# A change to a kernel

A Trainium2 kernel in raw Bass. Each change is traced through the code before it is run; then its result is given, and at the end why.

## The inputs

From the reference program:

~~~python
D_MODEL = 1024
BATCH = 1
SEQ = 512
DEPTH = 2
CHUNK = 64
N_MEM = 256
SB_HEADS = 8
SB_HEAD_DIM = 64
SB_WIDTH = SB_HEADS * SB_HEAD_DIM
SB_BLOCK = 128
CV_WIDTH = D_MODEL // 2
CV_KERNEL = 31
SC_WIDTH = D_MODEL // 2
SC_KERNEL = 3
N_BRANCH = 3
OFF_SB = 0
OFF_CV = OFF_SB + 3 * SB_WIDTH
OFF_SC = OFF_CV + 2 * CV_WIDTH
OFF_GATE = OFF_SC + 3 * SC_WIDTH
IN_WIDTH = OFF_GATE + N_BRANCH * D_MODEL
XA_HEADS = 4
XA_HEAD_DIM = D_MODEL // XA_HEADS
PEER_HEADS = 8
N_KEYS = 128
N_EXPERTS = N_KEYS * N_KEYS
PEER_KEY_DIM = 128
PEER_TOPK = 16
PEER_BLOCK = 128
kernel_name = "hybrid_sb_conformer_shortconv_peer_block"
_drawn_inputs = setup_inputs
def setup_inputs(seed: int = 0) -> dict:
    key = jax.random.key(seed)
    ks = jax.random.split(key, 24)
    f32 = jnp.float32
    nrm = lambda k, shape, s: jax.random.normal(k, shape, f32) * s
    gain = lambda k, shape: 1.0 + 0.01 * jax.random.normal(k, shape, f32)
    L, D = DEPTH, D_MODEL
    return {
        "x": jax.random.normal(ks[0], (BATCH, SEQ, D), f32),
        "mem": jax.random.normal(ks[1], (BATCH, N_MEM, D), f32),
        "norm_mix_g": gain(ks[2], (L, D)),
        "w_in": nrm(ks[3], (L, D, IN_WIDTH), D ** -0.5),
        "conv_dw_w": nrm(ks[4], (L, CV_KERNEL, CV_WIDTH), CV_KERNEL ** -0.5),
        "conv_dw_b": nrm(ks[5], (L, CV_WIDTH), 0.01),
        "conv_ln_g": gain(ks[6], (L, CV_WIDTH)),
        "conv_ln_b": nrm(ks[7], (L, CV_WIDTH), 0.01),
        "sc_w": nrm(ks[8], (L, SC_KERNEL, SC_WIDTH), SC_KERNEL ** -0.5),
        "w_branch": nrm(ks[9], (L, N_BRANCH, SB_WIDTH, D), SB_WIDTH ** -0.5),
        "b_gate": nrm(ks[10], (L, N_BRANCH * D), 0.01),
        "w_out": nrm(ks[11], (L, D, D), D ** -0.5),
        "norm_xa_g": gain(ks[12], (L, D)),
        "norm_mem_g": gain(ks[13], (L, D)),
        "xa_wq": nrm(ks[14], (L, D, D), D ** -0.5),
        "xa_wkv": nrm(ks[15], (L, D, 2 * D), D ** -0.5),
        "xa_wo": nrm(ks[16], (L, D, D), D ** -0.5),
        "norm_ffn_g": gain(ks[17], (L, D)),
        "peer_wq": nrm(ks[18], (L, D, PEER_HEADS * 2 * PEER_KEY_DIM), D ** -0.5),
        "peer_keys": nrm(ks[19], (L, PEER_HEADS, 2, N_KEYS, PEER_KEY_DIM), PEER_KEY_DIM ** -0.5),
        "peer_u": nrm(ks[20], (L, N_EXPERTS, D), D ** -0.5),
        "peer_v": nrm(ks[21], (L, N_EXPERTS, D), PEER_HEADS ** -0.5),
        "final_g": gain(ks[22], (D,)),
    }
def setup_inputs(seed=0):
    import zlib
    import numpy as np
    out = dict(_drawn_inputs(seed))
    spreads = {}
    factors = {'conv_ln_g': 3.082,
     'conv_ln_b': 3.306,
     'b_gate': 3.616,
     'norm_xa_g': 5.547,
     'norm_mem_g': 4.755,
     'final_g': 31.926,
     'norm_ffn_g': 3.615}
    for name, (base, spread) in spreads.items():
        noise = np.random.default_rng([zlib.crc32(name.encode()), seed]).standard_normal(out[name].shape)
        drawn = base * np.exp(spread * noise) if base else spread * noise
        out[name] = __import__('jax').numpy.asarray(drawn.astype(out[name].dtype))
    for name, factor in factors.items():
        out[name] = (out[name] * factor).astype(out[name].dtype)
    return out
~~~

## The kernel

This version passes the check below. Parts that the changes do not touch are left out, as marked.

~~~python
from contextlib import ExitStack
import concourse.bass as bass
from concourse import mybir
P = 128
T = 512
D = 1024
KC = D // P
LAYERS = 2
TB = T // P
N_MEM = 256
MB = N_MEM // P
SB_TILES = 4
SB_HEADS = 8
CV_TAPS = 31
SC_TAPS = 3
XA_HEADS = 4
XA_DH = D // XA_HEADS
PH = 8
LISTS = 2 * PH
NK = 128
TOPK = 16
SEL = PH * TOPK
NEG = -3.0e38
PAR, PAR_COLS = {}, 0
for _n, _c in (("mix_g", KC), ("xa_g", KC), ("mem_g", KC), ("ffn_g", KC), ("cw", SB_TILES * CV_TAPS),
               ("cb", SB_TILES), ("lng", SB_TILES), ("lnb", SB_TILES), ("scw", SB_TILES * SC_TAPS),
               ("bg", 3 * KC), ("fin_g", KC)):
    PAR[_n] = PAR_COLS
    PAR_COLS += _c
GT = P
DT = T - GT
DB = DT // P
FRONT = 12 + 8 + 12
BACK = 8 + 16 + 8 + 8 + 16
GATES = 3 * KC
PAIRS = NK // 2
FIRST = FRONT // 4 + KC + BACK // 4
GROUPS = P // 16
HALVES = 2 * GROUPS
LEAD = 11
BLOCK = HALVES + 1
EARLY = PAIRS
HELD = 2
STORED = EARLY - HELD
assert LEAD % 2 and LEAD + DB * BLOCK + 2 == EARLY
SELS_OF = (1, 1, 2)
SEL_EARLY = sum(SELS_OF) * HALVES
GB = 4
QUAD = 8
STEPS = 16
SELS = (SEL - SEL_EARLY) // (PAIRS // STEPS)
assert SEL_EARLY % GB == 0 and SELS % GB == 0
USES = FIRST + 4 * PAIRS // 4
G1 = FRONT // 4 + KC
FR = FRONT // 4 - 1
ROUNDED = [FR + KC - 1 + 8 + USES - FIRST] * 3 + [FR + 8 + USES - FIRST]
STREAM = 4 * PAIRS
HROWS = 16
ROUNDS = 2 * KC
F32 = mybir.dt.float32
F32R = mybir.dt.float32r
BF16 = mybir.dt.bfloat16
U32 = mybir.dt.uint32
ACT = mybir.ActivationFunctionType
ALU = mybir.AluOpType
AX = mybir.AxisListType
ZW = [T - P * sb for sb in range(TB)]
ZO = [0, 512, 1024, 896]
ZCOLS = sum(ZW)
CONSTS = ("ident", "ones", "negones", "tri", "iota", "negmask", "steps")
SEGS = ((0, 1, 16), (1, 2, 8), (3, 4, 4), (7, 8, 2), (15, 1, 1))
ROW_START = [16 * g + r * w for g, (_, n, w) in enumerate(SEGS) for r in range(n)]
CAND = sum(n * w for _, n, w in SEGS)
assert len(ROW_START) == TOPK and all((i + 1) * (w + 1) > TOPK for f, n, w in SEGS for i in range(f, f + n))
def build_trunk(nc, xT, memT, par_d, const_d, front_d, gates_d, branch_d, back_d, keys_d, expert_d, up_rows, down_rows, outT):
    gate_d = nc.dram_tensor("gate_table", (DB * GROUPS, P, NK, 16), F32, kind="Internal").ap()
    early_d = nc.dram_tensor("early_gelu", (2 * EARLY, P, DT), F32, kind="Internal").ap()
    ctx = ExitStack()
    with ctx:
        def sem(name):
            return ctx.enter_context(nc.semaphore(name))
        top = [(nc.sbuf_base + 63) // 64 * 64]
        def region(size):
            at = top[0]
            top[0] += (size + 31) // 32 * 32
            return at
        def place(name, at, shape, dt):
            return nc.alloc_sbuf_tensor_at(name, [P] + list(shape), dt, offset=at)
        SLOT = [0, 1024, 2048, 3072]
        RING = 3 * 1024 + 1536
        RAW = region(RING * 4)
        raw = place("raw", RAW, [RING], F32)
        WHI, WLO = region(RING * 4), region(RING * 4)
        whi = place("whi", WHI, [RING], F32R)
        wlo = place("wlo", WLO, [RING], F32R)
        TAIL = 4 * 1024 * 4
        early_odd = (place("early0", RAW + TAIL, [DT], F32), place("early1", WHI + TAIL, [DT], F32))
        selT = place("selT", WLO + TAIL, [3, P], F32)
        h = place("h", region(KC * T * 4), [KC, T], F32)
        XHI, XLO = region(KC * T * 4), region(KC * T * 4)
        xhi = place("xhi", XHI, [KC, T], F32R)
        xlo = place("xlo", XLO, [KC, T], F32R)
        xtok = place("xtok", XHI, [KC, T], F32)[:, :, 0:GT]
        acc = place("acc", XLO, [KC, T], F32)[:, :, 0:GT]
        E = region(24 * T * 4)
        bhi = place("bhi", E, [12, T], F32R)
        blo = place("blo", E + 12 * T * 4, [12, T], F32R)
        sp = place("sp", E + 4 * T * 4, [ZCOLS], F32)
        soft = place("soft", E + 16 * T * 4, [ZCOLS], F32)
        mhi = place("mhi", E + 8192, [KC, N_MEM], F32R)
        mlo = place("mlo", E + 16384, [KC, N_MEM], F32R)
        xvT = place("xvT", E + 24576, [KC, N_MEM], F32)
        xkT = place("xkT", E + 32768, [KC, N_MEM], F32)
        xv = place("xv", E + 40960, [MB, D], F32)
        ohi = place("ohi", E, [KC, T], F32R)
        olo = place("olo", E + 16384, [KC, T], F32R)
        F = region(16 * T * 4)
        qT = place("qT", F, [SB_TILES, T], F32)
        kT = place("kT", F + 8192, [SB_TILES, T], F32)
        vT = place("vT", F + 16384, [SB_TILES, T], F32)
        conv = place("conv", F + 16384, [SB_TILES, T], F32)
        vtok = place("vtok", F + 24576, [TB, T], F32)
        sc_c = place("sc_c", F, [T], F32)
        sc_o = place("sc_o", F + 2048, [T], F32)
        yt = place("yt", F + 8192, [2, T], F32)
        mghi = place("mghi", F, [KC, T], F32R)
        mglo = place("mglo", F + 16384, [KC, T], F32R)
        xqT = place("xqT", F, [KC, T], F32)
        prob = place("prob", F + 16384, [2, TB * N_MEM], F32)
        probT = place("probT", F + 24576, [MB, T], F32)
        S = E + 65536 + 4096
        gbuf = place("gbuf", E, [2, NK, 16], F32)
        cand = place("cand", E + 16384, [PH, CAND], F32)
        onehot2 = place("onehot2", E + 24576, [HROWS, NK], F32)
        gtile = (place("gtile0", S, [DB * GROUPS, QUAD, 16], F32), place("gtile1", E + 12288, [DB * GROUPS, QUAD, 16], F32))
        act_e = place("act_e", E + 24576, [2, 2, DT], F32)
        accd = place("accd", S, [DB, D], F32)
        ubuf = place("ubuf", E + 32768, [GB, KC, GT], F32)
        vbuf = place("vbuf", E + 49152, [GB, KC, GT], F32)
        keys = place("keys", E, [LISTS, NK], F32)
        gidx = place("gidx", E + 65536, [SEL], U32)
        gsel = place("gsel", E + 65536 + 512, [SEL], F32)
        weighted = place("weighted", E + 65536 + 1024, [2, DT], F32)
        early_even = (weighted[:, 0, :], weighted[:, 1, :])
        def early(i, m):
            return early_even[m] if i % 2 == 0 else early_odd[m][:, :]
        picks2 = (place("picks0", S, [SEL], F32), place("picks1", S + 512, [SEL], F32))
        rank = place("rank", S + 1024, [2, SEL], U32)
        eidx = place("eidx", S + 2048, [3, SEL], F32)
        vals = place("vals", S + 3584, [TB, LISTS, TOPK], F32)
        inds = place("inds", S + 7680, [TB, LISTS, 1 + TOPK], U32)
        eh = place("eh", E, [2, 2, DT], F32R)
        el = place("el", E + 2 * 2 * DT * 4, [2, 2, DT], F32R)
        const = place("const", region(6 * 512 + 128), [6 * P + 2 * TOPK], F32)
        shifts = place("shifts", region(32), [2], U32)
        four, fifteen = shifts[:, 0:1], shifts[:, 1:2]
# ... lines 157 to 160 left out
        SQ = region(4 * T * 4)
# ... lines 162 to 165 left out
        def share(dt0, b):
            return sg_first[:, :] if dt0 and b == 0 else sg[:, b, :]
        pqT = place("pqT", SQ, [2, T], F32)
        rest = place("rest", SQ + 2 * T * 4, [TB, NK], F32)
        UP = region(SB_TILES * (T + 30) * 4 + (T + 2) * 4)
# ... lines 171 to 178 left out
        ps = ctx.enter_context(nc.psum_tensor("ps", [P, 8, T], F32))
        def up_bank(i, m):
            return {0: 0, 1: 2, EARLY - 1: 0}.get(i, 4) + m
        def acc_bank(tb, half):
            return 2 + 2 * tb + half
        def dot_col(e):
            return small[:, 8 + e % GB:9 + e % GB]
        def gelu_col(e):
            return small[:, 12 + e % GB:13 + e % GB]
        def coef_col(e):
            return small[:, 16 + e % GB:17 + e % GB]
# ... lines 190 to 192 left out
        OUT_BANK = (0, 1, 2, 4, 6, 3, 5, 0)
        def cst(name, w=P):
            k = CONSTS.index(name) * P
            return const[:, k:k + w]
        def pc(name, k):
            k += PAR[name]
            return par[:, k:k + 1]
# ... lines 200 to 241 left out
        NORMS = 4 * KC
        zps = ps[:, 4:7, :].rearrange("p a b -> p (a b)")
        @block.sync
        def _(sp_):
# ... lines 246 to 248 left out
            def feed(s, L, use, row, src, width=1024):
                at = eng.snap(row)
                n = eng.snap(L * USES + use)
                eng.wait_ge(split[s], n)
                eng.dma_start(raw[:, SLOT[s]:SLOT[s] + width], src[at]).then_inc(loaded[s], 16)
            with eng.Fori(0, LAYERS) as L:
                lay = eng.snap(L * 1)
                eng.dma_start(par[:, :], par_d[lay]).then_inc(par_loaded, 16)
                with eng.Fori(0, FRONT // 4) as i:
                    for s in range(4):
                        feed(s, L, i, L * FRONT + i * 4 + s, front_d)
                with eng.Fori(0, KC) as i:
                    for s in range(3):
                        feed(s, L, i + FRONT // 4, L * GATES + i * 3 + s, gates_d)
                    feed(3, L, i + FRONT // 4, L * KC + i, branch_d, 1536)
                eng.wait_ge(conv_ready, (L + 1) * SB_TILES)
                eng.dma_start(mem[:, :, :], memT).then_inc(mem_loaded, 16)
                XB = (BACK - LISTS) // 4
                with eng.Fori(0, XB) as i:
                    for s in range(4):
                        feed(s, L, i + G1, L * BACK + i * 4 + s, back_d)
                for s in range(4):
                    feed(s, L, G1 + XB, L * BACK + (s + BACK - LISTS), back_d)
                lay = eng.snap(L * 1)
                eng.wait_ge(h_ready, (L + 1) * ROUNDS)
                eng.dma_start(keys[:, :, :], keys_d[lay]).then_inc(keys_loaded, 16)
                with eng.Fori(1, LISTS // 4) as i:
                    for s in range(4):
                        feed(s, L, i + (G1 + XB), L * BACK + i * 4 + (s + BACK - LISTS), back_d)
                def stream(n):
                    feed(n % 4, L, FIRST + n // 4, L * STREAM + n, expert_d)
                def store_early(i):
                    for m in range(2):
                        eng.wait_ge(early_ready[m], L * EARLY + (i + 1))
                        eng.dma_start(early_d[2 * (i + HELD) + m], early(i, m)).then_inc(early_stored[2 * (i % 2) + m], 16)
                def store_gates(y):
                    eng.wait_ge(g_copied, L * (DB * P // 4) + (4 * y + 4))
                    eng.dma_start(gate_d[y], gbuf[:, y % 2, :, :]).then_inc(g_stored[y % 2], 16)
                for n in range(4):
                    stream(n)
                for i in range(EARLY):
                    for m in range(2):
                        stream(2 * i + 4 + m)
                    b, k = divmod(i - LEAD - 3, BLOCK)
                    if i >= LEAD + 3 and k < HALVES and k % 2 == 0:
                        store_gates(b * GROUPS + k // 2)
                    if 1 <= i <= STORED:
                        store_early(i - 1)
                for s in range(4):
                    eng.wait_ge(early_stored[s], (L + 1) * (STORED // 2 * 16))
                eng.nop(nofuse=True)
                with eng.Fori(0, PAIRS // 2 - 1) as k:
                    for s in range(4):
                        feed(s, L, k + (FIRST + PAIRS // 2 + 1), L * STREAM + k * 4 + (2 * PAIRS + 4 + s), expert_d)
            eng.wait_ge(out_ready, KC)
            eng.dma_start(outT, h[:, :, :]).then_inc(out_stored, 16)
            eng.wait_ge(out_stored, 16)
        @block.gpsimd
        def _(pool):
            eng = nc.gpsimd
            def cut(s, L, use, width=1024):
                a, b = SLOT[s], SLOT[s] + width
                pool.wait_ge(loaded[s], (L * USES + use + 1) * 16)
                pool.wait_ge(used[s], L * USES + use)
                pool.nop(nofuse=True)
                eng.tensor_copy(whi[:, a:b], raw[:, a:b])
                pool.drain()
                eng.tensor_tensor(wlo[:, a:b], raw[:, a:b], whi[:, a:b].bitcast(F32), ALU.subtract).then_inc(split[s], 1)
            def low(s, L, count):
                a, b = SLOT[s], SLOT[s] + 1024
                pool.wait_ge(rounded[s], L * ROUNDED[s] + count)
                eng.tensor_tensor(wlo[:, a:b], raw[:, a:b], whi[:, a:b].bitcast(F32), ALU.subtract).then_inc(split[s], 1)
            def lows(L, n, done):
                with pool.Fori(0, n) as i:
                    for s in range(4):
                        low(s, L, i + (FR + (KC - 1 if s < 3 else 0) + done + 1))
            with pool.Fori(0, LAYERS) as L:
                def low_up(n):
                    low(n % 4, L, FR + (KC - 1 if n % 4 < 3 else 0) + 8 + n // 4 + 1)
                for s in range(4):
                    cut(s, L, L * 0)
                for s in range(3):
                    cut(s, L, FRONT // 4)
                cut(3, L, FRONT // 4, width=1536)
                with pool.Fori(1, KC) as i:
                    for s in range(3):
                        low(s, L, i + FR)
                    cut(3, L, i + FRONT // 4, width=1536)
                with pool.Fori(G1, G1 + 4) as i:
                    for s in range(4):
                        cut(s, L, i)
                lows(L, 5, 0)
                with pool.Fori(G1 + 9, G1 + 11) as i:
                    for s in range(4):
                        cut(s, L, i)
                lows(L, 6, 5)
                def up_row(e):
                    if e >= GB:
                        pool.wait_ge(dot_done, L * SEL + (e - GB + 1))
                    pool.nop(nofuse=True)
                    eng.indirect_dma_start(ubuf[:, e % GB, :, :].rearrange("p a b -> p (a b)"), None, up_rows,
                                           bass.IndirectOffsetOnAxis(ap=gidx[:, e:e + 1], axis=0)).then_inc(u_loaded[e % GB], 16)
                def down_row(e):
                    if e >= GB:
                        pool.wait_ge(axpy_done, L * SEL + (e - GB + 1))
                    pool.nop(nofuse=True)
                    eng.indirect_dma_start(vbuf[:, e % GB, :, :].rearrange("p a b -> p (a b)"), None, down_rows,
                                           bass.IndirectOffsetOnAxis(ap=gidx[:, e:e + 1], axis=0)).then_inc(v_loaded[e % GB], 16)
                low_up(12)
                low_up(13)
                pool.wait_ge(gidx_ready, L + 1)
                for e in range(GB):
                    up_row(e)
                for e in range(GB):
                    down_row(e)
                old = range(0)
                for count in [n for n in SELS_OF for _ in range(HALVES)] + [(SEL - SEL_EARLY) // PAIRS] * PAIRS + [0]:
                    new = range(old.stop, old.stop + count)
                    for e in new:
                        if e + GB < SEL:
                            up_row(e + GB)
                    for e in old:
                        if e + GB < SEL:
                            down_row(e + GB)
                    old = new
        @block.scalar
        def _(act):
            A = nc.scalar.activation
            eps6, eps5 = small[:, 0:1], small[:, 1:2]
            def panel(s, L, use):
                act.wait_ge(used[s], L * USES + use + 1)
            def round_panel(s, L, use):
                act.wait_ge(loaded[s], (L * USES + use + 1) * 16)
                A(whi[:, SLOT[s]:SLOT[s] + 1024], raw[:, SLOT[s]:SLOT[s] + 1024], ACT.Copy).then_inc(rounded[s], 1)
            def norm(L, k, src, w, hi, final=None, summed=False):
                for c in range(KC):
                    n = k * KC + c
                    if final is not None:
                        act.wait_ge(h_final, final + c + 1)
                    act.wait_ge(sq_used, L * NORMS + (n - 1 if n >= 2 else 0))
                    A(sq[:, c % 2, 0:w], src(c), ACT.Square).then_inc(sq_ready, 1)
                if summed:
                    act.wait_ge(sums_done, L * 2 + k)
                else:
                    act.wait_ge(sq_used, L * NORMS + (k + 1) * KC)
                A(std[:, 0:w], ps[:, 7, 0:w], ACT.Sqrt, scale=1.0 / D, bias=eps6).then_inc(std_ready, 1)
                for c in range(KC if hi is not None else 0):
                    norm_hi(L, k, w, hi, c)
            def norm_hi(L, k, w, hi, c):
                act.wait_ge(xf_ready, L * NORMS + k * KC + c + 1)
                A(hi[:, c, :], xf[:, c % 2, 0:w], ACT.Copy).then_inc(xhi_ready, 1)
            def load_gates(j, q, y0, y1):
                at = act.snap(j * (2 * STEPS) + QUAD * q)
                act.dma_start(gtile[q % 2][:, y0:y1, :, :], gate_d[y0:y1, :, bass.ds(at, QUAD), :].rearrange("h p a t -> p h a t")).then_inc(gt_loaded[q % 2], 16)
            def gates_stored(L, n):
                for s in range(2):
                    act.wait_ge(g_stored[s], (L * (DB * GROUPS // 2) + n) * 16)
                act.nop(nofuse=True)
            def load_acts(j, r):
                at = act.snap(j * (2 * STEPS) + 2 * r)
                act.dma_start(act_e[:, r % 2, :, :], early_d[bass.ds(at, 2)].rearrange("a p t -> p a t")).then_inc(act_loaded[r % 2], 16)
            act.wait_ge(consts_ready, 4)
            act.wait_ge(x_loaded, 16)
            with act.Fori(0, LAYERS) as L:
                act.wait_ge(par_loaded, (L + 1) * 16)
                norm(L, 0, lambda c: h[:, c, :], T, xhi, L * KC)
                for i in range(12):
                    panel(i % 4, L, i // 4)
                    A((qT, kT, vT)[i // 4][:, i % 4, :], ps[:, i % 4, :], ACT.Copy, scale=0.125 if i < 4 else 1.0).then_inc(qkv_copied, 1)
                    round_panel(i % 4, L, i // 4 + 1)
                for b in range(TB):
                    act.wait_ge(vt_done, L * TB + b + 1)
                    A(vtok[:, b, :], ps[:, 4 + b, :], ACT.Copy).then_inc(vt_copied, 1)
                def cv(ct):
                    n = 2 * ct + 1
                    panel(n % 4, L, 3 + n // 4)
                    act.wait_ge(cv_u, L * SB_TILES + max(0, ct - 1))
                    A(xf[:, ct % 2, :], ps[:, n % 4, :], ACT.Sigmoid).then_inc(cv_sig, 1)
                def next_panel(n):
                    panel(n % 4, L, 3 + n // 4)
                    round_panel(n % 4, L, 4 + n // 4)
                def sc_copy(ct):
                    n = 8 + 3 * ct + 1
                    panel(n % 4, L, 3 + n // 4)
                    act.wait_ge(sc_cx, L * SB_TILES + ct)
                    A(sc_c[:, :], ps[:, n % 4, :], ACT.Copy).then_inc(sc_copied, 1)
                def sc_hi(ct):
                    act.wait_ge(sc_y, L * SB_TILES + ct + 1)
                    A(bhi[:, 8 + ct, :], yt[:, ct % 2, :], ACT.Copy).then_inc(shi_ready, 1)
                for hd in range(SB_HEADS):
                    n = L * SB_HEADS + hd + 1
                    act.wait_ge(z_done, n)
                    A(soft[:, :], zps[:, 0:ZCOLS], ACT.Abs)
                    act.drain()
                    A(soft[:, :], soft[:, :], ACT.Exp, scale=-1.0)
                    act.drain()
                    A(soft[:, :], soft[:, :], ACT.Ln, bias=1.0).then_inc(ln_ready, 1)
                    next_panel(2 * hd)
                    act.wait_ge(c_done, n)
                    A(soft[:, :], zps[:, 0:ZCOLS], ACT.Exp).then_inc(a_ready, 1)
                    if hd < 4:
                        cv(hd)
                    next_panel(2 * hd + 1)
                    if hd >= 4 and hd != 5:
                        sc_copy(max(0, hd - 5))
                    if hd >= 6:
                        sc_hi(hd - 6)
                    if hd % 2:
                        act.wait_ge(y_done, n)
                        A(bhi[:, hd // 2, :], ps[:, 7, :], ACT.Copy).then_inc(yhi_ready, 1)
                sc_hi(2)
                sc_copy(3)
                sc_hi(3)
                def gate(dt, b):
                    panel(b, L, FRONT // 4 + dt)
                    A(share(dt == 0, b), ps[:, b if dt else GATE_BANK0[b], :], ACT.Sigmoid, bias=pc("bg", b * KC + dt)).then_inc(gate_sig, 1)
                    if dt + 1 < KC:
                        round_panel(b, L, FRONT // 4 + dt + 1)
                for ct in range(SB_TILES):
                    act.wait_ge(dev_ready, L * SB_TILES + ct + 1)
                    if ct >= 2:
                        act.wait_ge(var_done, L * SB_TILES + ct - 1)
                    A(sq[:, ct % 2, :], conv[:, ct, :], ACT.Square).then_inc(dsq_ready, 1)
                    if ct == 1:
                        gate(0, 0)
                act.wait_ge(var_done, (L + 1) * SB_TILES)
                A(std[:, :], ps[:, 7, :], ACT.Sqrt, scale=1.0 / (SB_TILES * P), bias=eps5).then_inc(ln_std, 1)
# ... lines 476 to 490 left out
                def kv_copy(i):
                    panel(i % 4, L, base + i // 4)
                    A((xkT if i < 8 else xvT)[:, i % 8, :], ps[:, i % 8, 0:N_MEM], ACT.Copy).then_inc(kv_copied, 1)
                    if i >= 4:
                        round_panel(i % 4, L, base + i // 4 + 1)
# ... lines 496 to 502 left out
                def xq_copy(i):
                    panel(i % 4, L, base + 4 + i // 4)
                    A(xqT[:, i, :], ps[:, 2 + i % 2, :], ACT.Copy, scale=XA_DH ** -0.5).then_inc(xq_copied, 1)
                    round_panel(i % 4, L, base + 4 + i // 4 + 1)
                def xv_copy():
                    for m in range(MB):
                        act.wait_ge(xvt_done, L * MB + m + 1)
                        A(xv[:, m, :], ps[:, 4 + 2 * m:6 + 2 * m, :].rearrange("p a b -> p (a b)"), ACT.Copy).then_inc(xvt_copied, 1)
                def xs_exps(hd):
                    act.wait_ge(xs_neg, L * XA_HEADS + hd + 1)
                    for tb in range(TB):
                        a = 8 + 4 * (hd % 2) + tb
                        A(prob[:, hd % 2, tb * N_MEM:(tb + 1) * N_MEM],
                          ps[:, tb // 2, (tb % 2) * N_MEM:(tb % 2 + 1) * N_MEM],
                          ACT.Exp, bias=small[:, a:a + 1], accum_out=small[:, a + 8:a + 9]).then_inc(xs_exp, 1)
                def xt_copies(hd):
                    act.wait_ge(xo_done, L * (XA_HEADS * 2) + hd * 2)
                    for m in range(MB):
                        act.wait_ge(xt_done, L * (XA_HEADS * MB) + hd * MB + m + 1)
                        A(probT[:, m, :], ps[:, 4 + m, :], ACT.Copy).then_inc(xt_copied, 1)
                def xo_copies(hd):
                    for c in range(2):
                        act.wait_ge(xo_done, L * (XA_HEADS * 2) + hd * 2 + c + 1)
                        A(ohi[:, 2 * hd + c, :], ps[:, 6 + c, :], ACT.Copy).then_inc(xohi_ready, 1)
# ... lines 527 to 555 left out
                def early_pair(i, sels=()):
                    for m in range(2):
                        if m:
                            for e in sels:
                                coef(e)
                        n = 2 * i + m
                        panel(n % 4, L, FIRST + n // 4)
                        act.wait_ge(early_stored[n % 4], (L * (STORED // 2) + i // 2) * 16)
                        A(early(i, m), ps[:, up_bank(i, m), 0:DT], ACT.Gelu).then_inc(early_ready[m], 1)
                        round_panel(n % 4, L, FIRST + n // 4 + 1)
                def pick_weights(t):
                    act.wait_ge(pick_diff, L * TB + t + 1)
                    A(picks2[t % 2][:, :], picks2[t % 2][:, :], ACT.Exp).then_inc(pick_exp, 1)
                def pick_turn(t):
                    act.wait_ge(selT_done, L * DB + t)
                    A(selT[:, :, :].rearrange("p a b -> p (a b)"), ps[:, 6, 0:3 * P], ACT.Copy).then_inc(selT_ready, 1)
                def row_copies(b, k):
                    y = b * GROUPS + k // 2
                    if k % 2 == 0:
                        act.wait_ge(g_stored[y % 2], (L * (DB * GROUPS // 2) + y // 2) * 16)
                    for q in range(2 * k, 2 * k + 2):
                        act.wait_ge(rows_free, (L * DB + b) * P + (4 * q + 4 + HROWS))
                        A(gbuf[:, y % 2, :, 4 * (q % 4):4 * (q % 4) + 4], ps[:, q % 4, :].rearrange("p (t n) -> p n t", t=4), ACT.Copy).then_inc(g_copied, 1)
                def shares(b, k):
                    act.wait_ge(hot_ready, L * (DB * HALVES) + b * HALVES + k + 1)
                    for t in range(8 * k, 8 * k + 8):
                        A(onehot1[:, t % HROWS, :], onehot1[:, t % HROWS, :], ACT.Copy, scale=selT[:, 2, t:t + 1]).then_inc(rows_ready, 1)
                def coef(e, j=0):
                    act.wait_ge(dot_done, L * SEL + j * SELS + (e + 1))
                    A(gelu_col(e), dot_col(e), ACT.Gelu)
                    act.drain()
                    at = act.snap(j * SELS + (L * 0 + e))
                    A(coef_col(e), gelu_col(e), ACT.Copy, scale=gsel[:, bass.ds(at, 1)]).then_inc(coef_ready, 1)
# ... lines 589 to 597 left out
                for b in range(DB):
                    i = LEAD + b * BLOCK
                    shares(b, 0)
                    for _ in range(SELS_OF[b]):
                        coef(e)
                        e += 1
                    for k in range(HALVES):
                        new = range(e, e + SELS_OF[b]) if k + 1 < HALVES else range(e, e)
                        early_pair(i + k, new)
                        e = new.stop
                        row_copies(b, k)
                        if k + 1 < HALVES:
                            shares(b, k + 1)
                        if k == HALVES - 2 and b + 1 < DB:
                            pick_weights(b + 2)
                        if b == DB - 1 and k in (4, 7):
                            gates_stored(L, 8)
                            load_gates(L * 0, 0, 8 * (k // 7), 8 * (k // 7) + 8)
                    early_pair(i + HALVES)
                    if b + 1 < DB:
                        pick_turn(b + 2)
# ... lines 619 to 623 left out
                def round_share(j, r):
                    act.wait_ge(w_ready, L * PAIRS + j * STEPS + (r + 1))
                    A(eh[:, r % 2, :, :], weighted[:, :, :], ACT.Copy).then_inc(eh_ready, 1)
                load_gates(L * 0, 1, 0, 6)
# ... lines 628 to 635 left out
                def steps(j, first, last):
                    e = SEL_EARLY
                    for r in range(STEPS):
                        for m in range(2):
                            s = 2 * (r % 2) + m
                            if not (first and r < 2):
                                panel(s, L, j * (STEPS // 2) + (FIRST + PAIRS // 2 + r // 2 - 1))
                                round_panel(s, L, j * (STEPS // 2) + (FIRST + PAIRS // 2 + r // 2))
                        if not (first and r == 0):
                            round_share(j, r)
# ... lines 646 to 649 left out
                        if not (first and r < HELD or last and r + 2 >= STEPS):
                            load_acts(j, r + 2)
                        while e < SEL_EARLY + SELS * (r + 1) // STEPS:
                            coef(e, j)
                            e += 1
                        if not (first and r < 3 or last and r + 5 >= STEPS):
                            load_gates(j, (r + 5) // 4, 6 * ((r + 1) % 4), 6 * ((r + 1) % 4) + 6)
                steps(L * 0, True, False)
                with act.Fori(1, PAIRS // STEPS - 1) as j:
                    steps(j, False, False)
                steps(L * 0 + (PAIRS // STEPS - 1), False, True)
                for half in range(2):
                    for tb in range(2):
# ... lines 663 to 666 left out
        def _(dve):
            V = nc.vector
            TT, TS, STT = V.tensor_tensor, V.tensor_scalar, V.scalar_tensor_tensor
            drain = dve.drain
            def panel(s, L, use):
                dve.wait_ge(used[s], L * USES + use + 1)
            def low(n):
                s = n % 4
                a = SLOT[s]
                dve.wait_ge(rounded[s], L * ROUNDED[s] + (FR + (KC - 1 if s < 3 else 0) + 8 + n // 4 + 1))
                TT(wlo[:, a:a + 1024], raw[:, a:a + 1024], whi[:, a:a + 1024].bitcast(F32), ALU.subtract).then_inc(split[s], 1)
            def front_low(n):
                s = n % 4
                a = SLOT[s]
                dve.wait_ge(rounded[s], L * ROUNDED[s] + n // 4)
                TT(wlo[:, a:a + 1024], raw[:, a:a + 1024], whi[:, a:a + 1024].bitcast(F32), ALU.subtract).then_inc(split[s], 1)
            def hold(s_, n):
                dve.wait_ge(s_, n)
                dve.nop(nofuse=True)
# ... lines 686 to 689 left out
                def low(c):
                    dve.wait_ge(xhi_ready, L * NORMS + k * KC + c + 1)
                    TT(lo[:, c, :], xf[:, c % 2, 0:w], hi[:, c, :].bitcast(F32), ALU.subtract).then_inc(xlo_ready, 1)
# ... lines 693 to 700 left out
            def sum_squares(L, k, w):
                for c in range(1, KC):
                    if c > 1:
                        drain()
                    dve.wait_ge(sq_ready, L * NORMS + k * KC + c + 1)
                    TT(std[:, 0:w], sq[:, 0, 0:w] if c == 1 else std[:, 0:w], sq[:, c % 2, 0:w], ALU.add).then_inc(sq_used, 2 if c == 1 else 1)
# ... lines 707 to 718 left out
            with dve.Fori(0, LAYERS) as L:
# ... lines 720 to 727 left out
                def cv(ct):
                    dve.wait_ge(cv_sig, L * SB_TILES + ct + 1)
                    TT(upad[:, ct, 30:30 + T], ps[:, (2 * ct) % 4, :], xf[:, ct % 2, :], ALU.mult).then_inc(cv_u, 1)
                def taps(ct, lo, hi):
                    for k in range(lo, hi):
                        drain()
                        w = pc("cw", ct * CV_TAPS + k)
                        if k == 0:
                            ins = TS(conv[:, ct, :], upad[:, ct, 0:T], w, pc("cb", ct), ALU.mult, ALU.add)
                        else:
                            ins = STT(out=conv[:, ct, :], in0=upad[:, ct, k:k + T], scalar=w, in1=conv[:, ct, :], op0=ALU.mult, op1=ALU.add)
                    if hi == CV_TAPS:
                        ins.then_inc(conv_ready, 1)
                def sc(ct):
                    b0, x0 = 8 + 3 * ct, 8 + 3 * ct + 2
                    dve.wait_ge(sc_copied, L * SB_TILES + ct + 1)
                    panel(x0 % 4, L, 3 + x0 // 4)
                    TT(cpad[:, 2:2 + T], ps[:, x0 % 4, :], sc_c[:, :], ALU.mult).then_inc(sc_cx, 1)
                    drain()
                    TS(sc_o[:, :], cpad[:, 0:T], pc("scw", ct * SC_TAPS), None, ALU.mult)
                    for k in range(1, SC_TAPS):
                        drain()
                        STT(out=sc_o[:, :], in0=cpad[:, k:k + T], scalar=pc("scw", ct * SC_TAPS + k), in1=sc_o[:, :], op0=ALU.mult, op1=ALU.add)
                    drain()
                    TT(yt[:, ct % 2, :], ps[:, b0 % 4, :], sc_o[:, :], ALU.mult).then_inc(sc_y, 1)
                def sc_lo(ct):
                    dve.wait_ge(shi_ready, L * SB_TILES + ct + 1)
                    TT(blo[:, 8 + ct, :], yt[:, ct % 2, :], bhi[:, 8 + ct, :].bitcast(F32), ALU.subtract).then_inc(slo_ready, 1)
# ... lines 756 to 812 left out
                def residual(use, part=range(KC)):
                    for i in part:
                        panel(i % 4, L, use + i // 4)
                        TT(h[:, i, :], h[:, i, :], ps[:, i % 4, :], ALU.add).then_inc(h_ready, 1)
# ... lines 817 to 824 left out
                def softmax(hd):
                    a = 8 + 4 * (hd % 2)
                    dve.wait_ge(xs_done, L * XA_HEADS + hd + 1)
                    V.tensor_reduce(small[:, a + 16:a + 20], ps[:, 0:2, :].rearrange("p a (b m) -> p (a b) m", b=2), AX.X, ALU.max)
                    drain()
                    TS(small[:, a:a + 4], small[:, a + 16:a + 20], -1.0, None, ALU.mult).then_inc(xs_neg, 1)
                    dve.wait_ge(xs_exp, (L * XA_HEADS + hd + 1) * TB)
                    V.reciprocal(small[:, a + 24:a + 28], small[:, a + 8:a + 12])
                    drain()
                    for tb in range(TB):
                        TS(prob[:, hd % 2, tb * N_MEM:(tb + 1) * N_MEM], prob[:, hd % 2, tb * N_MEM:(tb + 1) * N_MEM],
                           small[:, a + 24 + tb:a + 25 + tb], None, ALU.mult).then_inc(xs_norm, 1)
# ... lines 837 to 871 left out
                    def chosen(q):
                        TT(l4[:, q], l4[:, q], i4[:, q].unsqueeze(2).to_broadcast([P, 2, TOPK, TOPK]), ALU.mult)
# ... lines 874 to 888 left out
                def pick_gaps(t):
                    p3 = picks2[t % 2][:, :].rearrange("p (h k) -> p h k", k=TOPK)
                    V.tensor_copy(small[:, 40:48], p3[:, :, 0])
                    drain()
                    TT(p3, p3, small[:, 40:48].unsqueeze(2).to_broadcast([P, PH, TOPK]), ALU.subtract).then_inc(pick_diff, 1)
                def pick_shares(t, out):
                    p3 = picks2[t % 2][:, :].rearrange("p (h k) -> p h k", k=TOPK)
                    dve.wait_ge(pick_exp, L * TB + t + 1)
                    V.tensor_reduce(small[:, 48:56], p3, AX.X, ALU.add)
                    drain()
                    V.reciprocal(small[:, 40:48], small[:, 48:56])
                    drain()
                    return TT(out.rearrange("p (h k) -> p h k", k=TOPK), p3,
                              small[:, 40:48].unsqueeze(2).to_broadcast([P, PH, TOPK]), ALU.mult)
# ... lines 903 to 923 left out
                def dot(e):
                    dve.wait_ge(u_loaded[e % GB], (L * (SEL // GB) + e // GB + 1) * 16)
                    V.tensor_tensor_reduce(out=ubuf[:, e % GB, :, :], in0=ubuf[:, e % GB, :, :], in1=xtok, scale=1.0, scalar=0.0,
                                           op0=ALU.mult, op1=ALU.add, accum_out=dot_col(e)).then_inc(dot_done, 1)
                def axpy(e):
                    dve.wait_ge(v_loaded[e % GB], (L * (SEL // GB) + e // GB + 1) * 16)
                    dve.wait_ge(coef_ready, L * SEL + e + 1)
                    STT(out=acc, in0=vbuf[:, e % GB, :, :], scalar=coef_col(e), in1=acc, op0=ALU.mult, op1=ALU.add).then_inc(axpy_done, 1)
                n, lead_low = 0, 14
                for t, k in [(0, k) for k in range(LISTS // 2, HALVES)] + [(1, k) for k in range(HALVES)]:
                    pick(t, k)
                    n += 1
                    if (t, k) == (0, HALVES - 1):
                        drain()
                        STT(out=eidx[:, 2, :], in0=eidx[:, 0, :], scalar=float(NK), in1=eidx[:, 1, :], op0=ALU.mult, op1=ALU.add)
# ... lines 939 to 942 left out
                        TS(base_col, base_col, float(NK * NK), None, ALU.add)
                    if (t, k) == (1, HALVES - 1):
                        drain()
                        pick_gaps(1)
# ... lines 947 to 951 left out
                def onehots(b, k):
                    at = 8 * k % HROWS
                    dve.wait_ge(rows_free, (L * DB + b) * P + (8 * k + 8))
                    for q, hot in ((1, onehot2), (0, onehot1)):
                        ins = TT(hot[:, at:at + 8, :], selT[:, q, 8 * k:8 * k + 8].unsqueeze(2).to_broadcast([P, 8, NK]),
                                 cst("iota").unsqueeze(1).to_broadcast([P, 8, NK]), ALU.is_equal)
                    ins.then_inc(hot_ready, 1)
                def axpys(sels):
                    for n, x in enumerate(sels):
                        if n:
                            drain()
                        axpy(x)
                e, old = 0, range(0)
                for b in range(DB):
# ... lines 966 to 975 left out
                    hold(selT_ready, L * DB + b + 1)
                    for k in range(HALVES):
                        if k:
                            low(2 * (i + k))
                        onehots(b, k)
                        new = range(e, e + SELS_OF[b])
                        for x in new:
                            dot(x)
# ... lines 984 to 991 left out
                    if b + 1 < DB:
                        drain()
                        pick_gaps(b + 2)
                    low(2 * (i + HALVES))
                    low(2 * (i + HALVES) + 1)
                    if b + 1 < DB:
                        pick_shares(b + 2, eidx[:, 2, :]).then_inc(pick_ready, 1)
                for n in range(2 * (LEAD + DB * BLOCK), 2 * EARLY):
                    low(n)
                def by_group(x):
                    return x.rearrange("p m (h t) -> p m h t", t=16)
                for r in range(PAIRS):
                    k, q = r % 2, r // 4 % 2
                    gates = gtile[q][:, :, 2 * (r % 4):2 * (r % 4) + 2, :].rearrange("p h m t -> p m h t")
                    drain()
                    dve.wait_ge(gt_loaded[q], (L * (PAIRS // 8) + r // 8 + 1) * (4 * 16))
                    if r == 0:
                        for m in range(2):
# ... lines 1010 to 1016 left out
                    else:
                        dve.wait_ge(act_loaded[k], (L * (STORED // 2) + r // 2) * 16)
                        TT(by_group(weighted[:, :, :]), by_group(act_e[:, k, :, :]), gates, ALU.mult).then_inc(w_ready, 1)
                    new = range(e, SEL_EARLY + (SEL - SEL_EARLY) * (r + 1) // PAIRS)
                    for x in new:
                        dot(x)
                    low(2 * PAIRS + 2 * r)
                    dve.wait_ge(eh_ready, L * PAIRS + r + 1)
                    TT(el[:, k, :, :], weighted[:, :, :], eh[:, k, :, :].bitcast(F32), ALU.subtract).then_inc(el_ready, 1)
                    low(2 * PAIRS + 2 * r + 1)
                    axpys(old)
                    old, e = new, new.stop
# ... lines 1029 to 1045 left out
        def _(pe):
            MM, TR = nc.tensor.matmul, nc.tensor.transpose
# ... lines 1048 to 1060 left out
            def two_linears(L, use, ahi, alo, ready):
                for s in range(2):
                    pe.wait_ge(split[s], L * USES + use + 1)
                for c in range(KC):
                    pe.wait_ge(xlo_ready, ready + (c + 1))
                    for s in range(2):
                        a = SLOT[s] + c * P
                        for n, (w, x) in enumerate(((whi, ahi), (whi, alo), (wlo, ahi))):
                            ins = MM(ps[:, s, :], w[:, a:a + P], x[:, c, :], start=(c == 0 and n == 0), stop=(c == KC - 1 and n == 2), skip_group_check=True)
                        if c == KC - 1:
                            ins.then_inc(used[s], 1)
            def norm(L, k, w):
                for c in range(KC):
                    pe.wait_ge(sq_ready, L * NORMS + k * KC + c + 1)
                    MM(ps[:, 7, 0:w], cst("ones"), sq[:, c % 2, 0:w], start=(c == 0), stop=(c == KC - 1)).then_inc(sq_used, 1)
            def norm_summed(L, k, w):
                pe.wait_ge(sq_used, L * NORMS + (k + 1) * KC)
                MM(ps[:, 7, 0:w], cst("ones"), std[:, 0:w], start=True, stop=True).then_inc(sums_done, 1)
            def idle_work(bank, n):
                for _ in range(n):
                    MM(ps[:, bank, :], cst("ident"), const[:, 0:T], start=True, stop=True)
            pe.wait_ge(consts_ready, 4)
            pe.nop(nofuse=True)
            with pe.Fori(0, LAYERS) as L:
# ... lines 1085 to 1099 left out
                def front(n, part=range(KC)):
                    if part[0]:
                        pass
                    elif 4 <= n < 8:
                        pe.wait_ge(cv_u, L * SB_TILES + n // 2 - 1)
                    elif 8 <= n < 12:
                        pe.wait_ge(cv_u, L * SB_TILES + (4 if n >= 10 else 3))
                    elif n >= 12:
                        tile, which = divmod(n - 12, 3)
                        pe.wait_ge((sc_y, sc_copied, sc_cx)[which], L * SB_TILES + tile + 1)
                    linear(n % 4, L, 3 + n // 4, ps[:, n % 4, :], xhi, xlo, part=part)
# ... lines 1111 to 1136 left out
                def branch(dt, b, bank, last=2, each=None):
                    linear(3, L, dt + FRONT // 4, ps[:, bank, :], bhi, blo, range(4 * b, 4 * b + 4), 4 * b, None if b == last else br_done, each=each)
# ... lines 1139 to 1154 left out
                def first_gate(dt):
                    pe.wait_ge(gate_sig, (L * KC + dt) * 3 - 2)
                    linear(0, L, dt + FRONT // 4, ps[:, 0, :], xhi, xlo)
                def other_gates(dt):
                    pe.wait_ge(gate_sig, (L * KC + dt) * 3)
                    pe.wait_ge(br_used, (L * KC + dt) * 3)
                    for b in range(1, 3):
                        linear(b, L, dt + FRONT // 4, ps[:, b, :], xhi, xlo)
                    for b in range(3):
                        branch(dt, b, 3 + b)
# ... lines 1165 to 1192 left out
                def xa_query(i):
                    if i >= 2:
                        pe.wait_ge(xq_copied, L * KC + i - 1)
                    linear(i % 4, L, G1 + 6 + i // 4, ps[:, 2 + i % 2, :], xhi, xlo)
                def xa_scores(hd):
                    pe.wait_ge(xs_exp, (L * XA_HEADS + hd) * TB)
                    pe.wait_ge(xq_copied, L * KC + 2 * hd + 2)
                    for tb in range(TB):
                        for c in range(2):
                            ins = MM(ps[:, tb // 2, (tb % 2) * N_MEM:(tb % 2 + 1) * N_MEM],
                                     xqT[:, 2 * hd + c, tb * P:(tb + 1) * P], xkT[:, 2 * hd + c, :], start=(c == 0), stop=(c == 1))
                    ins.then_inc(xs_done, 1)
                def xa_turn(hd):
                    pe.wait_ge(xs_norm, (L * XA_HEADS + hd + 1) * TB)
                    pe.wait_ge(xt_copied, L * (XA_HEADS * MB) + hd * MB)
                    for m in range(MB):
                        for tb in range(TB):
                            a = tb * N_MEM + m * P
                            ins = TR(ps[:, 4 + m, tb * P:(tb + 1) * P], prob[:, hd % 2, a:a + P], cst("ident"))
                        ins.then_inc(xt_done, 1)
                def xa_out(hd):
                    pe.wait_ge(xt_copied, L * (XA_HEADS * MB) + (hd + 1) * MB)
                    pe.wait_ge(xolo_ready, L * KC + 2 * hd)
                    for c in range(2):
                        for m in range(MB):
                            ins = MM(ps[:, 6 + c, :], xv[:, m, (2 * hd + c) * P:(2 * hd + c + 1) * P], probT[:, m, :], start=(m == 0), stop=(m == MB - 1))
                        ins.then_inc(xo_done, 1)
                def wo(s, row, part=range(KC)):
                    linear(s, L, G1 + 8 + row, ps[:, s, :], ohi, olo, part=part)
# ... lines 1222 to 1266 left out
                def query(l):
                    if l >= 4:
                        pe.wait_ge(pq_copied, L * LISTS + l - 3)
                    linear(l % 4, L, G1 + 10 + l // 4, ps[:, l % 4, :], xhi, xlo)
                def score(l):
                    pe.wait_ge(pq_copied, L * LISTS + l + 1)
                    if l >= 4:
                        pe.wait_ge(score_used, (L * LISTS + l - 3) * TB)
                    for tb in range(TB):
                        ins = MM(ps[:, 4 + l % 4, tb * NK:(tb + 1) * NK], pqT[:, l % 2, tb * P:(tb + 1) * P], keys[:, l, :], start=True, stop=True)
                    ins.then_inc(score_done, 1)
# ... lines 1278 to 1283 left out
                def turn_gathered(n, x):
                    for c in range(KC):
                        ins = TR(ps[:, 2 * n + c // 4, (c % 4) * P:(c % 4 + 1) * P], x[:, c, 0:GT].bitcast(F32), cst("ident"))
                    ins.then_inc(xt_turned, 1)
                def early_pair(i, parity, use, bank=4):
                    for m in range(2):
                        pe.wait_ge(early_ready[m], L * EARLY + i)
                        linear(2 * parity + m, L, FIRST + use, ps[:, bank + m, 0:DT], xhi, xlo, t0=GT)
                def turn(t):
                    pe.wait_ge(pick_ready, L * DB + t)
                    for q in range(3):
                        ins = TR(ps[:, 6, q * P:(q + 1) * P], eidx[:, q, :], cst("ident"))
                    ins.then_inc(selT_done, 1)
# ... lines 1297 to 1309 left out
                for b in range(DB):
                    at = LEAD + b * BLOCK
                    with pe.Fori(0, GROUPS) as g:
                        for half in range(2):
                            early_pair(g * 2 + (at + half), (at + half) % 2, g + (at + half) // 2)
                            for k in range(8 * half, 8 * half + 8):
# ... lines 1316 to 1318 left out
                                MM(ps[:, k // 4, (k % 4) * NK:(k % 4 + 1) * NK], onehot2[:, k % HROWS, :], onehot1[:, k % HROWS, :],
                                   start=True, stop=True).then_inc(rows_free, 1)
                    early_pair(at + HALVES, at % 2, (at + HALVES) // 2)
                    if b + 1 < DB:
                        turn(b + 2)
# ... lines 1324 to 1327 left out
                def down(r, parity, use, first=False, last=False):
                    pe.wait_ge(el_ready, L * PAIRS + r + 1)
                    for m in range(2):
                        s = 2 * parity + m
                        pe.wait_ge(split[s], L * USES + use + (FIRST + PAIRS // 2 + 1))
                        for half in range(2):
                            a = SLOT[s] + half * T
# ... lines 1335 to 1343 left out
                down(L * 0 + 1, 1, L * 0)
                with pe.Fori(1, PAIRS // 2 - 1) as j:
                    for k in range(2):
                        down(j * 2 + k, k, j)
                down(L * 0 + PAIRS - 2, 0, L * 0 + PAIRS // 2 - 1)
                down(L * 0 + PAIRS - 1, 1, L * 0 + PAIRS // 2 - 1, last=True)
                pe.wait_ge(axpy_done, (L + 1) * SEL)
                for c in range(KC):
                    if c % 4 == 0:
# ... lines 1353 to 1360 left out
def kernel(**inputs):
# ... lines 1362 to 1365 left out
    def rows(w):
        lead, (K, N) = w.shape[:-2], w.shape[-2:]
        w = w.reshape(*lead, K // P, P, N // P, P)
        n = len(lead)
        return np.ascontiguousarray(w.transpose(*range(n), n + 2, n + 1, n, n + 3)).reshape(*lead, N // P, P, K)
    def cols(v):
        return v.reshape(LAYERS, -1, P).transpose(0, 2, 1)
# ... lines 1373 to 1386 left out
    const = np.concatenate([
        np.eye(P, dtype=np.float32), np.ones((P, P), np.float32), -np.ones((P, P), np.float32),
        -low, np.tile(i, (P, 1)), low * np.float32(-1e30),
        np.tile(np.float32(ROW_START), (P, 1)), np.tile(i[:TOPK], (P, 1))], axis=1)
    L = LAYERS
# ... lines 1392 to 1409 left out
    for name, v in data.items():
        v = np.ascontiguousarray(v)
        arrays[f"in_{name}"] = v
        args.append(nc.dram_tensor(f"in_{name}", v.shape, mybir.dt.from_np(v.dtype), kind="ExternalInput").ap())
    out = nc.dram_tensor("out", (P, KC, T), F32, kind="ExternalOutput").ap()
# ... lines 1415 to 1418 left out
~~~

## The check

Each version is built for the chip and then run in the instruction-level simulator with its race detector on. The run must end, and the outputs must be finite and agree with the reference within bounds. A version can fail by a data race, a semaphore race, a deadlock, NaN or inf, wrong values, a read of memory that it has not written, or a refusal by the build. The simulator fills memory that was never written with NaN and refuses most reads of bytes that still belong to an earlier tile.

## Change 1, to the kernel above

~~~diff
--- before.py
+++ after.py
@@ -43,7 +43,7 @@
 HELD = 2
 STORED = EARLY - HELD
 assert LEAD % 2 and LEAD + DB * BLOCK + 2 == EARLY
-SELS_OF = (1, 1, 2)
+SELS_OF = (1, 1, 1)
 SEL_EARLY = sum(SELS_OF) * HALVES
 GB = 4
 QUAD = 8
~~~

### Trace

1. The diff has one hunk: `SELS_OF = (1, 1, 2)` becomes `(1, 1, 1)`. Derived from it are `SEL_EARLY`, `SELS`, the gpsimd count list, the early selection ranges on ACT and DVE, the late ranges of `steps` and of the DVE `r` loop, and the columns `dot_col`, `gelu_col`, `coef_col`. Semaphores touched through them: `dot_done`, `coef_ready`, `axpy_done`, `u_loaded[0..3]`, `v_loaded[0..3]`. Buffers: `ubuf`, `vbuf`, `gsel`, `gidx`, `acc`.

2. Constants. `GROUPS = 8`, `HALVES = 16`, `PAIRS = 64`, `STEPS = 16`, `SEL = 128`. Before: `SEL_EARLY = 64`, `SELS = 64 // 4 = 16`. After: `SEL_EARLY = 48`, `SELS = 80 // 4 = 20`. Does the assert refuse? `48 % 4 == 0` and `20 % 4 == 0`, so it holds. No shape or allocation in the printed lines uses `SEL_EARLY` or `SELS`.

3. Early phase, b = 2. ACT runs `for _ in range(SELS_OF[b]): coef(e)`, then `range(e, e + SELS_OF[b])` for 15 more halves, giving e = 32..47. DVE runs `new = range(e, e + SELS_OF[b])` for 16 halves, giving dots 32..47. The gpsimd list has 16 ones for b = 2. These three agree, in the same shape as b = 0 and b = 1.

4. Late phase on ACT. `while e < SEL_EARLY + SELS * (r + 1) // STEPS` gives 48 + 20(r+1)//16. For r = 0 this is 49, for r = 3 it is 53, and for r = 15 it is 68, so 20 per block. With `j * SELS` = 0, 20, 40, 60 the blocks cover 48..127. The last `gsel` index is 60 + 67 = 127, which is in bounds. Since 20 is a multiple of `GB`, the column from static `e % GB` matches the real selection.

5. Late phase on DVE. `range(e, SEL_EARLY + (SEL - SEL_EARLY) * (r + 1) // PAIRS)` gives 48 + 80(r+1)//64. For r = 0 it is 49, for r = 3 it is 53 (dots 51 and 52), and for r = 63 it is 128. This equals ACT's partition of the range at each step.

6. Do two dots in one step break reuse of the four columns or buffers? At r = 3 dots 51 and 52 precede `axpys(old)` for 50. Axpys up to 49 are done, so column 52 % 4 = 0, last used by 48, is free. At r = 4 dot 53 follows axpy 50, while its column belonged to 49. Axpy 48 waited for `coef_ready`, so `dot_col` 0 had been read too. `up_row(e)` still waits for `dot_done` of e − 4, and `down_row(e)` for `axpy_done` of e − 4. That reuse is closed.

7. Late phase on gpsimd. The list adds `[(SEL - SEL_EARLY) // PAIRS] * PAIRS`. Before it was 64 // 64 = 1, so 64 + 64 = 128. Now 80 // 64 floors to 1, so 48 + 64 = 112. `new` therefore ends at range(111, 112), and the closing `[0]` adds none. The rows fetched are the initial 0..3 plus e + GB for e = 0..111, so the last `up_row` and the last `down_row` are both 115. Rows 116..127 are never requested.

8. Can the pacing before that stall? For `up_row(x)` gpsimd has earlier passed the wait in `down_row(x - 2)`, which needs axpy x − 6. By dot x the DVE has finished axpys at least up to x − 4, per step 6. No stall appears before 116.

9. Where is the gap met? After r = 54, e = 48 + 80·55//64 = 48 + 68 = 116. At r = 55 the bound is 48 + 70 = 118, so `dot(116)` runs in layer 0. It waits for `u_loaded[0]` ≥ (0 + 29 + 1)·16 = 480. The issued rows of slot 0 are 0, 4, ..., 112, which is 29 rows, or 464. The wait needs 16 more.

10. Could layer 1's `up_row(0)` supply the missing 16? Gpsimd enters L = 1 and meets `cut(0, 1, 0)`, which waits for `loaded[0]` ≥ (USES + 1)·16. Before that feed, SP needs the remaining layer-0 splits, made by DVE's `low(2 * PAIRS + 2 * r)` after the blocked dot. Even past that, `gidx_ready` ≥ 2 would be needed ahead of `up_row(0)`. DVE is stuck, so nothing arrives. ACT waits for `dot_done` in `coef`, and PE for `el_ready` and later `axpy_done` ≥ 128. The Trainium skill's page "Debugging Trainium Hangs" names an unsatisfiable semaphore wait as a usual cause of a hang.

11. Lines of `steps`, `down`, `pick` and `linear` are left out in part; the finding needs none of them. The one fault found is certain on every schedule: gpsimd floors 80/64 to 1 per step while DVE and ACT consume 80 selections. No race, wrong operand or bad index was found ahead of it. The forecast is a hang in layer 0 at `dot(116)`.

Verdict before the run: it deadlocks (chance of passing: 2 in 100).

### Result

The version deadlocked.

~~~text
DeadlockException: Deadlock detected!
simulate(): machine quiescent with 11 timeline(s) still parked — deadlock:
  Core 0: PL waits for SP, SP waits for PL.
  The program has branches, so an instruction said to be still to come may never run.
  Core 0: PL is stuck at I-2053 (EventSemaphore, just before kernel.py:314): loaded0 (Sem100) is 1456 and must be >= 1520. SP I-159 (DMACopy, kernel.py:253) adds 16 on each pass of its loop, and SP is stuck in that loop at I-18106; 38 more instructions would add to it.
  Core 0: SP is stuck at I-18106 (FusedRegOps, just before kernel.py:253): split2 (Sem110) is 89 and must be >= 90. PL I-2068 (TensorTensor, kernel.py:316) adds 1 on each pass of its loop, and PL is stuck in that loop at I-2053; 74 more instructions would add to it.
  Core 0: DVE is stuck at I-12739 (CustomDveAnt, kernel.py:926): u_loaded0 (Sem205) is 464 and must be >= 480. PL I-2280 (DMACopy, kernel.py:349) adds 16 on each pass of its loop, and PL is s
~~~

## Trying a fix

Steps 7 and 9 found this: DVE holds `u_loaded0` at 464 against 480 in `dot(116)`. Step 10 explains PL at `loaded0` 1456 of 1520 and SP at `split2` 89 of 90. Gpsimd needs DVE's per-step counts; the message is cut inside DVE's entry.

~~~diff
--- before.py
+++ after.py
@@ -363,5 +363,5 @@
                     down_row(e)
                 old = range(0)
-                for count in [n for n in SELS_OF for _ in range(HALVES)] + [(SEL - SEL_EARLY) // PAIRS] * PAIRS + [0]:
+                for count in [n for n in SELS_OF for _ in range(HALVES)] + [(SEL - SEL_EARLY) * (r + 1) // PAIRS - (SEL - SEL_EARLY) * r // PAIRS for r in range(PAIRS)] + [0]:
                     new = range(old.stop, old.stop + count)
                     for e in new:
~~~

The late counts become 1, 1, 1, 2 repeated and sum to 80, so rows up to 127 are fetched. Gpsimd waits for the dots and the older axpys of each step in DVE's own order. With at most two selections a step, selection x − 4 lies at least two steps back, so no cycle forms and `GB` columns suffice. The remaining risk is a left-out line that assumes one selection per late step, which seems unlikely. Chance of passing: 90 in 100.

The patched version passed the check.

The run confirms that all 128 selections now complete and that the outputs agree; the patched version was not run on a chip. The patch cures the fault: its only further waits are those that `up_row` and `down_row` make for rows 116 to 127, and it keeps `SELS_OF = (1, 1, 1)`, and gives up neither an overlap nor a part of the change. The assert on `SEL_EARLY` and `SELS` does not compare the counts of gpsimd and DVE; one that did would refuse the mismatch at build, but would not by itself make this change work.

## Why change 1 failed

The rule that decides the case comes from the code: a semaphore wait needs an increment that some instruction will issue, and each dot or axpy waits for a row that gpsimd must have requested. Before the change the division 64 // 64 was exact, so the floored count and DVE's cumulative split agreed. A chip would hang too (not run).

The trace in hindsight. Steps 7 and 9 decided it and hold: the floored count leaves the last rows unrequested, and the exact wait that meets the gap is named. Step 10 foresaw gpsimd in layer 1 at `cut(0, 1, 0)`; its claim that SP lacks splits owed by DVE holds too. Steps 6 and 8 recount correctly: the patched version, which runs through all 128 selections in the simulator, agrees with step 6, and the message, with all 29 loads of slot 0 issued, agrees with step 8. The deciding steps needed no left-out line.

To carry over. When a constant that divides work between phases changes, sum the trips each engine derives from it: a floored per-step count times the steps falls short of a cumulative floor once the division is no longer exact.
